# A change to a kernel

A Trainium2 kernel in Tile. Each change is traced through the code before it is run; then its result is given, and at the end why.

## The inputs

From the reference program:

~~~python
D_MODEL = 1024
BATCH = 1
SEQ = 1024
DEPTH = 1
DEC_BATCH = 8
DEC_SEQ = 8
PAST_LEN = 8192
PAGE_SIZE = 128
D_MIX = D_MODEL
D_A = D_MIX // 2
D_B = D_MIX - D_A
HEAD_A = 128
H_A = D_A // HEAD_A
DK = HEAD_A
DV = HEAD_A
HEAD_B = 128
H_B = D_B // HEAD_B
CHUNK_A = 64
CHUNK_B = 128
D_IN = 4 * D_A + 3 * D_B
EPS = 1e-6
kernel_name = "hymba_hgrn2_chunkmlp_step"
_first_inputs = setup_inputs
_narrow_inputs = setup_inputs
_drawn_inputs = setup_inputs
def setup_inputs(seed: int = 0) -> dict:
    key = jax.random.key(seed)
    ks = jax.random.split(key, 14)
    f32 = jnp.float32
    x_prompt = jax.random.normal(ks[0], (BATCH, SEQ, D_MODEL), f32)
    x_sample = jax.random.normal(ks[1], (DEC_BATCH, DEC_SEQ, D_MODEL), f32)
    state_hgrn = 0.3 * jax.random.normal(ks[2], (DEPTH, DEC_BATCH, H_A, DK, DV), f32)
    norm_g = 1.0 + 0.02 * jax.random.normal(ks[3], (DEPTH, D_MODEL), f32)
    w_in = jax.random.normal(ks[4], (DEPTH, D_MODEL, D_IN), f32) * D_MODEL ** -0.5
    lb_logits = 0.5 * jax.random.normal(ks[5], (DEPTH + 1, D_A), f32)
    hgrn_norm_g = 1.0 + 0.02 * jax.random.normal(ks[6], (DEPTH, D_A), f32)
    sgu_ln_g = 1.0 + 0.02 * jax.random.normal(ks[7], (DEPTH, D_B), f32)
    sgu_ln_b = 0.02 * jax.random.normal(ks[8], (DEPTH, D_B), f32)
    w_s = jax.random.normal(ks[9], (DEPTH, H_B, CHUNK_B, CHUNK_B), f32) * CHUNK_B ** -0.5
    b_s = 1.0 + 0.1 * jax.random.normal(ks[10], (DEPTH, H_B, CHUNK_B), f32)
    w_out = jax.random.normal(ks[11], (DEPTH, D_MIX, D_MODEL), f32) * D_MIX ** -0.5
    final_norm_g = 1.0 + 0.02 * jax.random.normal(ks[12], (D_MODEL,), f32)
    return {"x_prompt": x_prompt, "x_sample": x_sample, "state_hgrn": state_hgrn,
            "norm_g": norm_g, "w_in": w_in, "lb_logits": lb_logits,
            "hgrn_norm_g": hgrn_norm_g, "sgu_ln_g": sgu_ln_g, "sgu_ln_b": sgu_ln_b,
            "w_s": w_s, "b_s": b_s, "w_out": w_out, "final_norm_g": final_norm_g}
def setup_inputs(seed=0):
    import zlib
    import numpy as np
    out = dict(_first_inputs(seed))
    spreads = {}
    factors = {}
    for name, (base, spread) in spreads.items():
        noise = np.random.default_rng([zlib.crc32(name.encode()), seed]).standard_normal(out[name].shape)
        drawn = base * np.exp(spread * noise) if base else spread * noise
        out[name] = __import__('jax').numpy.asarray(drawn.astype(out[name].dtype))
    for name, factor in factors.items():
        out[name] = (out[name] * factor).astype(out[name].dtype)
    return out
def setup_inputs(seed=0):
    out = dict(_narrow_inputs(seed))
    wider = {'hgrn_norm_g': 8.4, 'sgu_ln_g': 3.18, 'sgu_ln_b': 3.33, 'final_norm_g': 3.25}
    for name, times in wider.items():
        mean = out[name].mean()
        out[name] = (mean + times * (out[name] - mean)).astype(out[name].dtype)
    return out
def setup_inputs(seed=0):
    import zlib
    import numpy as np
    out = dict(_drawn_inputs(seed))
    spreads = {}
    factors = {}
    for name, (base, spread) in spreads.items():
        noise = np.random.default_rng([zlib.crc32(name.encode()), seed]).standard_normal(out[name].shape)
        drawn = base * np.exp(spread * noise) if base else spread * noise
        out[name] = __import__('jax').numpy.asarray(drawn.astype(out[name].dtype))
    for name, factor in factors.items():
        out[name] = (out[name] * factor).astype(out[name].dtype)
    return out
~~~

## The kernel

This version passes the check below. Parts that the changes do not touch are left out, as marked.

~~~python
from collections import deque
from contextlib import ExitStack
import numpy as np
import concourse.bass as bass
import concourse.tile as tile
from concourse import mybir
from concourse._compat import with_exitstack
F32 = mybir.dt.float32
F32R = mybir.dt.float32r
AF = mybir.ActivationFunctionType
ALU = mybir.AluOpType
AX = mybir.AxisListType
PSUM = bass.MemoryType.PSUM
P = 128
D = 1024
KD = 8
SEQ = 1024
NB = 8
NS = 64
T = SEQ + NS
NH = 4
NT = 9
EPS = 1e-6
HALVES = (slice(0, 512), slice(512, 1024))
SPLIT = 4
GELU_C = 0.044715
GELU_S = 2.0 * 0.7978845608028654 * GELU_C
GROUPS = ((0, 384, 3), (384, 768, 3), (768, 1088, 2))
Q_COL, F_COL, I_COL, ZA_COL, U_COL, V_COL, ZB_COL = (512 * j for j in range(7))
def build_consts():
    parts, cols, at = [], {}, 0
    def put(name, a):
        nonlocal at
        full = np.zeros((P, a.shape[1]), np.float32)
        full[: a.shape[0]] = a
        parts.append(full)
        cols[name] = (at, at + a.shape[1])
        at += a.shape[1]
    s = np.arange(P)[:, None]
    sl = s % 32
    def versions(block, sub, t):
        n = block // sub
        out = []
        for b in range(32 // block):
            for gap in range(1, n):
                for j in range(gap, n):
                    for r in range(sub):
                        out.append((b * block + j * sub + r, b * n + j - gap))
        return out
    def level(block, sub):
        ls = versions(block, sub, None)
        return np.concatenate([(sl // sub == blk) for _, blk in ls], axis=1)
# ... lines 53 to 55 left out
    for gap in (1, 2, 3):
        for b in range(8):
            for r in range(gap, 4):
                m1.append(sl == 4 * b + r - gap)
    m1 = np.concatenate([diag] + m1, axis=1)
    half = np.concatenate([(sl < 16)] * 16, axis=1)
    put("mask", np.concatenate([m1, level(16, 4), half], axis=1))
    m4 = np.concatenate([(sl // 4 == 2 * b) for b in range(4) for _ in range(4)], axis=1)
    put("mask_s", np.concatenate([m1, m4], axis=1))
    put("blk", (s // 32 == np.arange(P)[None, :] // 32))
    put("triu", (np.arange(P)[None, :] >= s))
    put("seq", (s // 8 == np.arange(8)[None, :]))
    put("seq2", (s % 64 // 8 == np.arange(8)[None, :]))
    put("four", np.broadcast_to((np.arange(P)[None, :] // 32 == np.arange(P)[None, :] % 32 // 8), (P, P)))
    put("rep", (np.arange(64)[None, :] % 8 == s)[:8])
    return np.concatenate(parts, axis=1), cols
CONSTS, CCOL = build_consts()
@with_exitstack
def trunk(ctx, tc, x_prompt, x_sample, state, w_in, ln_g, ln_b, b_s, w_out, final_g, xt_prompt, xt_sample, gcols, cols12,
          wst_s, consts, y_prompt, y_sample, st_prompt, st_sample, vc_prompt, vc_sample):
    nc = tc.nc
    V, S, G, PE = nc.vector, nc.scalar, nc.gpsimd, nc.tensor
    GATE, BLK, LOW = V, G, V
    mmul = PE.matmul
    xp = x_prompt[0]
    xs = x_sample.rearrange("b t d -> (b t) d")
    yp = y_prompt[0]
    ys = y_sample.rearrange("b t d -> (b t) d")
    win = w_in[0]
    wout = w_out[0]
    tiles = [(i * P, P) for i in range(8)] + [(SEQ, NS)]
    ctx.enter_context(tc.manual_schedule(engines={mybir.EngineType.PE}))
    keep = ctx.enter_context(tc.tile_pool(name="keep", bufs=1))
    wst = ctx.enter_context(tc.tile_pool(name="wst", bufs=2))
    we = ctx.enter_context(tc.tile_pool(name="we", bufs=3, side="right"))
    hpool = tc.alloc_tile_pool(name="hpool", bufs=1, side="right")
    psm = ctx.enter_context(tc.tile_pool(name="psm", bufs=3, space=PSUM))
    pss = ctx.enter_context(tc.tile_pool(name="pss", bufs=1, space=PSUM))
    psx = ctx.enter_context(tc.tile_pool(name="psx", bufs=3, space=PSUM))
    def bank(pool, name):
        return pool.tile([P, 512], F32, tag=pool.name, name=name)
    def mult(o, a, b, eng=V):
        eng.tensor_tensor(o, a, b, op=ALU.mult)
    idt = keep.tile([P, P], F32, name="idt")
    cst = keep.tile([P, CONSTS.shape[1] - P], F32, name="cst")
    def const(name):
        a, b = CCOL[name]
        return cst[:, a - P:b - P]
    half_c = keep.tile([P, 8], F32, name="half_c")
    euler = keep.tile([P, 8], F32, name="euler")
    vm = keep.tile([P, 8, 9 * P], F32, name="vm")
    vis = keep.tile([P, 512], F32, name="vis")
    hT = hpool.tile([P, 2, KD, T], F32R, name="hT")
    col12 = keep.tile([P, 12], F32, name="col12")
    lb = keep.tile([P, NH], F32, name="lb")
    lb1 = keep.tile([P, NH], F32, name="lb1")
    qs = keep.tile([P, 8, 80], F32, name="qs")
    fs = keep.tile([P, NH, NS], F32, name="fs")
    ks = keep.tile([P, NH, NS], F32, name="ks")
    zs = keep.tile([P, NH, NS], F32, name="zs")
    wtm = tc.alloc_tile_pool(name="wtm", bufs=8, reuse_waits="tile")
    px = tc.alloc_tile_pool(name="px", bufs=1, reuse_waits="tile")
    hs = wtm.tile([P, KD, 2, NS], F32R, tag="hs", bufs=1, name="hs")
    ones = vm[:, 4, 7 * P:8 * P]
    RAW = (0, 1, 8)
    xcols, xrows, rms = {}, {}, {}
    def scratch(b):
        return vm[:, 4:8, 256 * b:256 * b + 256].rearrange("p h (j t) -> p h j t", j=2)
    def load_cols(i, k0=0, k1=KD, by=nc.sync, place=None):
        n = tiles[i][1]
        if place is not None:
            xcols[i] = at = scratch(place)
            src = (xt_prompt[i] if i < 8 else xt_sample).rearrange("p (h j) t -> p h j t", j=2)
            for h in range(4):
                by.dma_start(at[:, h, :, :n], src[:, h])
            return
        if i not in xcols:
            xcols[i] = px.tile([P, KD, P], F32, tag="xc", bufs=3, name=f"xc{i}")
        by.dma_start(xcols[i][:, k0:k1, :n], (xt_prompt[i] if i < 8 else xt_sample)[:, k0:k1])
    xcols[8] = vm[:, 4:8, 6 * P:7 * P].rearrange("p h (j t) -> p h j t", j=2)
    def load_sample(k0, k1):
        nc.sync.dma_start(vm[:, 4 + k0 // 2:4 + k1 // 2, 6 * P:7 * P],
                          xt_sample[:, k0:k1].rearrange("p (h j) t -> p h (j t)", j=2))
    def col(i, k):
        xc = xcols[i]
        return xc[:, k // 2, k % 2] if len(xc.shape) == 4 else xc[:, k]
    def load_rows(i, place=None):
        t0, n = tiles[i]
        src = xp[t0:t0 + n] if i < 8 else xs
        if place is None:
            xrows[i] = px.tile([P, D], F32, tag="xt", bufs=2, name=f"xt{i}")
        else:
            xrows[i] = vm[:, 0:4, 256 * place:256 * place + 256]
            src = src.rearrange("t (h c) -> t h c", h=4)
        nc.sync.dma_start(xrows[i][:n], src)
        if i == 8:
            nc.sync.dma_start(xrows[i][NS:], src)
    def rsqrt_mean(out, ss, n_cols, count, rows=P):
        G.tensor_scalar(out, ss, 1.0 / count, EPS, op0=ALU.mult, op1=ALU.add)
        G.tensor_tensor(out, out, half_c[:rows, :n_cols], op=ALU.pow)
    gcol = keep.tile([P, KD], F32, name="gcol")
    nc.scalar.dma_start(gcol, gcols)
    warm = px.tile([P, D], F32, tag="xs", bufs=2, name="warm")[:, :P]
    V.memset(warm, 0.0)
# ... lines 160 to 163 left out
    def warm_up(times):
        for _ in range(times):
            mmul(wps[:, :P], lhsT=warm, rhs=warm, start=True, stop=True)
    warm_up(10)
    def raw_parts(i, k):
        t0, n = tiles[i]
        return [hT[:, j, k, t0:t0 + n] if i < 8 else hs[:, k, j] for j in range(2)]
    def raw_high(i, k, eng=None):
        hi, n = raw_parts(i, k)[0], tiles[i][1]
        if eng:
            eng.tensor_scalar(hi, col(i, k)[:, :n], gcol[:, k:k + 1], None, op0=ALU.mult)
            return
        S.activation(hi, col(i, k)[:, :n], AF.Copy, scale=gcol[:, k:k + 1])
    def raw_low(i, k):
        hi, lo = raw_parts(i, k)
        V.scalar_tensor_tensor(lo, col(i, k)[:, :tiles[i][1]], gcol[:, k:k + 1], hi.bitcast(F32), op0=ALU.mult, op1=ALU.subtract)
    def rms_x(i):
        n = P
        ss = px.tile([P, 1], F32, name=f"ss{i}")
        x = xrows.pop(i)[:n]
        S.activation(x, x, AF.Square, accum_out=ss[:n])
        rsqrt_mean(ss[:n], ss[:n], 1, D, n)
        rms[i] = ss
        yield
    spread = {}
    def diag_x(i):
        n = tiles[i][1]
        dg = vm[:, 5 + len(spread) % 3, 7 * P:7 * P + n]
        G.tensor_scalar(dg[:n], idt[:n, :n], rms[i][:n], None, op0=ALU.mult)
        spread[i] = dg
    def spread_x(i):
        n = tiles[i][1]
        ps = bank(psx, f"rb{i}")[:, :n]
        mmul(ps, lhsT=ones[:n], rhs=spread[i][:n], start=True, stop=True)
        spread[i] = ps
    def norm_x(i):
        t0, n = tiles[i]
        ps = spread[i]
        xn = px.tile([P, KD, P], F32, tag="xs", bufs=2, name=f"xn{i}")[:, :, :n]
        hi, lo = (hT[:, j, :, t0:t0 + n] if i < 8 else hs[:, :, j] for j in range(2))
        for b in range(2):
            c = slice(4 * b, 4 * b + 4)
            for k in range(4 * b, 4 * b + 4):
                V.scalar_tensor_tensor(xn[:, k], col(i, k)[:, :n], gcol[:, k:k + 1], ps, op0=ALU.mult, op1=ALU.mult)
                yield
            S.activation(hi[:, c], xn[:, c], AF.Copy)
        for b in range(2):
            c = slice(4 * b, 4 * b + 4)
            V.tensor_tensor(lo[:, c], xn[:, c], hi[:, c].bitcast(F32), op=ALU.subtract)
            yield
        if i == 8:
            for j in range(2):
                nc.sync.dma_start(hT[:, j, :, t0:t0 + n].bitcast(F32), hs[:, :, j].bitcast(F32))
    wparts = {}
    def load_wtm(col, ks, place):
        st = place[0].tile([P, KD, P], F32, tag=place[1], name=f"wst{col}_{ks[0]}").rearrange("p k e -> p (k e)").rearrange(
            "p (j c) -> p j c", j=2)
        for k in ks:
            hi = wtm.tile([P, 512], F32R, tag="wth", name=f"wth{col}_{k}")
            lo = wtm.tile([P, 512], F32R, tag="wtl", name=f"wtl{col}_{k}")
            wparts[col, k] = (hi, lo, st[:, k % 2])
        return st
    def fetch_wtm(col, st, ks, by=nc.sync):
        src = win[ks[0] * P:(ks[-1] + 1) * P, col:col + 512].rearrange("(j p) c -> p j c", p=P)
        by.dma_start(st[:, ks[0] % 2:ks[0] % 2 + len(ks)], src)
    def high_wtm(col, k):
        hi, lo, st = wparts[col, k]
        S.activation(hi, st, AF.Copy)
    def low_wtm(col, k, eng):
        hi, lo, st = wparts[col, k]
        eng.tensor_tensor(lo, st, hi.bitcast(F32), op=ALU.subtract)
        wparts[col, k] = (hi, lo)
    def tm_part(ps, col, i, ks):
        t0, n = tiles[i]
        for k in ks:
            wh, wl = wparts[col, k]
            h, l = (hT[:, j, k, t0:t0 + n] if i < 8 else hs[:, k, j] for j in range(2))
            if i < 8:
                pairs = ((h, wh), (l, wh), (h, wl))
            else:
                pairs = ((hs[:, k].rearrange("p j t -> p (j t)"), wh), (h, wl))
            for p, (a, w) in enumerate(pairs):
                m = P if p == 0 else n
                mmul(ps[:m], lhsT=a, rhs=w, start=(k == 0 and p == 0), stop=(k == 7 and p == len(pairs) - 1),
                     skip_group_check=i == 8)
    def tm_group(col, i):
        ps = bank(psm, f"tm{col}_{i}")
        tm_part(ps, col, i, range(KD))
        return ps
    def folded(a, b, ps, scale=1.0):
        S.activation(a, ps, AF.Copy, scale=scale)
        nc.sync.dma_start(b[:NS], a[NS:])
        nc.sync.dma_start(b[NS:], a[:NS])
    fold = []
    def evac_i(i, ps):
        if i in RAW and i < 8:
            S.activation(vm[:, 0:4, i * P:i * P + P], ps.rearrange("p (h e) -> p h e", h=NH), AF.Copy, scale=rms[i])
        elif i < 8:
            S.activation(vm[:, 0:4, i * P:i * P + P], ps.rearrange("p (h e) -> p h e", h=NH), AF.Copy)
        else:
            t = px.tile([P, 2, 512], F32, tag="xs", bufs=2, name="ifold")
            folded(t[:, 0], t[:, 1], ps, rms[i])
            fold.append(lambda: V.tensor_tensor(vis, t[:, 0], t[:, 1], op=ALU.add))
    seq = [2, 3, 4, 5, 6, 7]
    places = [(we, "weh")] * 3 + [(we, "wel")] * 3
    s01 = load_wtm(I_COL, (0, 1), places[0])
    with tc.manual_schedule(engines={mybir.EngineType.Activation, mybir.EngineType.SP}):
        fetch_wtm(I_COL, s01, (0,))
        load_cols(0, 0, 2)
        load_cols(1, 0, 2, nc.scalar)
        fetch_wtm(I_COL, s01, (1,))
        load_sample(0, 4)
        load_cols(0, 2, 4)
        load_cols(1, 2, 4)
        fetch_wtm(I_COL, load_wtm(I_COL, (2, 3), places[1]), (2, 3))
        load_cols(0, 4, KD)
        load_cols(1, 4, KD)
        S.activation(lb, half_c[:, 0:NH], AF.Sigmoid)
        load_sample(4, KD)
        fetch_wtm(I_COL, load_wtm(I_COL, (4, 5), places[2]), (4, 5))
        nc.sync.dma_start(idt, consts[:, 0:P])
        fetch_wtm(I_COL, load_wtm(I_COL, (6, 7), places[3]), (6, 7))
        load_rows(2)
        load_cols(2)
        load_rows(0, place=2)
        load_rows(3)
        load_cols(3, place=1)
        load_rows(1, place=3)
        load_rows(8, place=1)
        nc.sync.dma_start(cst, consts[:, P:])
        nc.sync.dma_start(col12, cols12)
        load_rows(4)
        load_cols(4, place=2)
    ps0, ps1, ps8 = bank(psm, "tmi0"), bank(psm, "tmi1"), bank(psm, "tmi8")
    A = {mybir.EngineType.DVE, mybir.EngineType.Activation, mybir.EngineType.Pool}
    with tc.manual_schedule(engines=A):
        for k in range(KD):
            if k == 0:
                high_wtm(I_COL, k)
            raw_high(0, k)
            if k:
                high_wtm(I_COL, k)
            raw_high(8, k)
            raw_high(1, k, G)
            if k == 7:
                list(rms_x(2))
                diag_x(2)
                list(rms_x(0))
            raw_low(0, k)
            low_wtm(I_COL, k, V)
            raw_low(1, k)
            raw_low(8, k)
            tm_part(ps0, I_COL, 0, (k,))
            tm_part(ps1, I_COL, 1, (k,))
            if k == 7:
                spread_x(2)
            tm_part(ps8, I_COL, 8, (k,))
        list(norm_x(2))
        list(rms_x(3))
        diag_x(3)
        evac_i(0, ps0)
        list(rms_x(1))
        evac_i(1, ps1)
        list(rms_x(8))
        evac_i(8, ps8)
        makes = {2: (4,), 3: (5,), 4: (6,), 5: (7,)}
        diags = {2: (4, 0), 3: (5,), 4: (6, 1), 5: (7, 8)}
        spreads = {2: (3,), 3: (4, 0), 4: (5,), 5: (6, 1), 6: (7, 8)}
        evacs = {}
        cols = {2: (5, 0), 4: (6, 1), 5: (7, None)}
        redo = None
        for a, i in enumerate(seq):
            ps = bank(psx if i == 2 else psm, f"tmi{i}")
            tm_part(ps, I_COL, i, range(2))
            for j in spreads.get(i, ()):
                spread_x(j)
            tm_part(ps, I_COL, i, range(2, KD))
            if i in cols:
                load_cols(cols[i][0], place=cols[i][1])
            if {2: 5, 3: 6, 4: 7}.get(i):
                load_rows({2: 5, 3: 6, 4: 7}[i])
            new = spreads.get(i, ())
            for j in makes.get(i, ()):
                list(rms_x(j))
            for j in diags.get(i, ()):
                diag_x(j)
            if new:
                list(norm_x(new[0]))
            for j, p in evacs.pop(i, ()):
                evac_i(j, p)
            if redo is not None:
                list(redo)
                redo = None
            if new[1:]:
                redo = norm_x(new[1])
                for _ in range(4):
                    next(redo)
            if i == 3:
                fold.pop()()
            evacs[seq[a + 1] if a + 1 < len(seq) else None] = ((i, ps),)
        evac_i(*evacs[None][0])
    for b, place in enumerate((places[4], places[5], places[0], places[1])):
        fetch_wtm(V_COL, load_wtm(V_COL, (2 * b, 2 * b + 1), place), (2 * b, 2 * b + 1))
    for k in range(KD):
        high_wtm(V_COL, k)
        low_wtm(V_COL, k, G if k in (3, 6) else V)
    px.release()
    pv_ = tc.alloc_tile_pool(name="pv", bufs=1, reuse_waits="tile")
    bsB = pv_.tile([P, NH, P], F32, name="bsB")
    lnB = [pv_.tile([P, 512], F32, name=f"lnB{j}") for j in range(2)]
    WT = pv_.tile([P, NH, P], F32, name="WT")
    WTs = pv_.tile([NS, NH, NB, 8], F32, name="WTs")
    ws = pv_.tile([P, NH, P], F32, tag="va", bufs=2, name="ws")
    nc.scalar.dma_start(ws, wst_s)
    nc.scalar.dma_start(bsB, b_s[0].rearrange("h t -> (h t)").partition_broadcast(P).rearrange("p (h t) -> p h t", h=NH))
    nc.scalar.dma_start(lnB[0], ln_g[0].partition_broadcast(P))
    nc.scalar.dma_start(lnB[1], ln_b[0].partition_broadcast(P))
    def small_setup_1():
        l0, l1 = col12[:, 0:4], col12[:, 4:8]
        m = pv_.tile([P, NH], F32, name="lbm")
        e = pv_.tile([P, 2, NH], F32, name="lbe")
        V.tensor_tensor(m, l0, l1, op=ALU.max)
        V.tensor_tensor(e[:, 0], l0, m, op=ALU.subtract)
        V.tensor_tensor(e[:, 1], l1, m, op=ALU.subtract)
        ef = e.rearrange("p a b -> p (a b)")
        G.tensor_tensor(ef, euler, ef, op=ALU.pow)
        V.tensor_tensor(m, e[:, 0], e[:, 1], op=ALU.add)
        V.reciprocal(m, m)
        mult(lb, e[:, 0], m)
        V.tensor_scalar(lb1, lb, -1.0, 1.0, op0=ALU.mult, op1=ALU.add)
        mult(WT, ws, const("triu").unsqueeze(1).to_broadcast([P, NH, P]))
    def small_setup_2():
        ps = bank(psx, "psws")
        pv = ps[:NS, :32].rearrange("p (h t) -> p h t", h=NH)
        w8 = pv_.tile([8, NH, 8], F32, name="w8")
        V.tensor_copy(w8, WT[0:8, :, 0:8])
        mmul(ps[:NS, :32], lhsT=const("rep")[:8], rhs=w8.rearrange("p h t -> p (h t)"), start=True, stop=True)
        for h in range(NH):
            mult(WTs[:, h], pv[:, h].unsqueeze(1).to_broadcast([NS, NB, 8]),
                 const("seq")[:NS].unsqueeze(2).to_broadcast([NS, NB, 8]))
    vns = {}
    def evac_v(i, ps):
        n = tiles[i][1]
        if i == 8:
            fa, fb = (pv_.tile([P, 512], F32, name=f"vfold{j}") for j in range(2))
            folded(fa, fb, ps)
            src = fb[:n]
            V.tensor_tensor(src, fa[:n], fb[:n], op=ALU.add)
        else:
            src = ps[:n]
        a = pv_.tile([P, 512], F32, tag="va", bufs=2, name=f"va{i}")[:n]
        vn = pv_.tile([P, 512], F32, tag="vg", bufs=4, name=f"vg{i}")[:n]
        S.activation(a, src, AF.Square)
        V.scalar_tensor_tensor(a, a, 1.0 / GELU_C, src, op0=ALU.add, op1=ALU.mult)
        S.activation(a, a, AF.Sigmoid, scale=GELU_S)
        mult(vn, a, src)
        st = pv_.tile([P, 6], F32, tag="bst", bufs=2, name=f"bst{i}")[:n]
        mv = pv_.tile([P, 2], F32, tag="bmv", bufs=2, name=f"bmv{i}")[:n]
        rs = pv_.tile([P, 1], F32, tag="brs", bufs=2, name=f"brs{i}")[:n]
        V.bn_stats(st, vn)
        V.bn_aggr(mv, st)
        rsqrt_mean(rs, mv[:, 1:2], 1, 1.0, n)
        V.tensor_scalar(vn, vn, mv[:, 0:1], rs, op0=ALU.subtract, op1=ALU.mult)
        mult(vn, vn, lnB[0][:n])
        V.tensor_tensor(vn, vn, lnB[1][:n], op=ALU.add)
        if i == 7:
            nc.sync.dma_start(vc_prompt.rearrange("a b t h e -> (a b t) (h e)"), vn)
# ... lines 431 to 433 left out
    def mix(i):
        t0, n = tiles[i]
        vn = vns.pop(i)
        ps = bank(psx, f"mix{i}")
# ... lines 438 to 441 left out
        if i < 8:
            V.tensor_tensor(vm[:, 4:8, t0:t0 + n], pv, bsB, op=ALU.add)
        else:
            for h in range(NH):
                V.tensor_tensor(vm[:, 4 + h, t0:t0 + n].rearrange("p (b t) -> p b t", b=NB),
                                pv[:, h].rearrange("p (b t) -> p b t", b=NB),
                                bsB[:, h, 0:8].unsqueeze(1).to_broadcast([P, NB, 8]), op=ALU.add)
    order = []
    for h in range(NH):
# ... lines 451 to 453 left out
    col_of = {"f": F_COL, "q": Q_COL, "u": U_COL, "zb": ZB_COL, "za": ZA_COL}
    e_tiles = list(dict.fromkeys((kind, h) for kind, h, _ in order))
    wes = {}
    def load_we():
        if not e_tiles:
            return []
        kind, h = e_tiles.pop(0)
        col = col_of[kind] + P * h
        hi = we.tile([P, KD, P], F32R, tag="weh", name=f"weh{kind}{h}")
        lo = we.tile([P, KD, P], F32R, tag="wel", name=f"wel{kind}{h}")
        wes[kind, h] = (hi, lo)
        halves = []
        for b in range(2):
            st = wst.tile([P, 4, P], F32, tag="wst", name=f"wes{kind}{h}_{b}")
            nc.sync.dma_start(st, win[b * 512:(b + 1) * 512, col:col + P].rearrange("(k p) e -> p k e", p=P))
            halves.append((hi[:, 4 * b:4 * b + 4], lo[:, 4 * b:4 * b + 4], st))
        return halves
    def split_we(hi, lo, st, eng=G):
        S.activation(hi, st, AF.Copy)
        yield
        eng.tensor_tensor(lo, st, hi.bitcast(F32), op=ALU.subtract)
        yield
    def et_part(ps, kind, h, g, ks):
        a, b, _ = GROUPS[g]
        hi, lo = wes[kind, h]
        for k in ks:
            for p, (wt, j) in enumerate(((hi, 0), (hi, 1), (lo, 0))):
                mmul(ps[:, :b - a], lhsT=wt[:, k], rhs=hT[:, j, k, a:b], start=(k == 0 and p == 0), stop=(k == 7 and p == 2))
    def et_group(kind, h, g):
        ps = bank(psm, f"{kind}{h}_{g}")
        et_part(ps, kind, h, g, range(KD))
        return ps
    vseq = [2, 3, 8, 4, 5, 6, 7, 0, 1]
    mixes = {3: (2,), 4: (3,), 6: (4,), 7: (5,), 8: (8, 6), 9: (7,), 10: (0,), 11: (1,)}
    for a, i in enumerate(vseq):
        ps = tm_group(V_COL, i)
        if a in (0, 2):
            (small_setup_1, None, small_setup_2)[a]()
        for j in mixes.get(a, ()):
            mix(j)
        evac_v(i, ps)
        if a >= 7:
            for a in load_we():
                list(split_we(*a))
    for a in load_we():
        list(split_we(*a))
    first = []
    for a in range(3):
        first.append(et_group(*order[a]))
        mix(mixes[9 + a][0])
    pv_.release()
    wtm.release()
    pw = ctx.enter_context(tc.tile_pool(name="pw", bufs=1, reuse_waits="tile"))
    pe = ctx.enter_context(tc.tile_pool(name="pe", bufs=1, reuse_waits="tile"))
    ph = tc.alloc_tile_pool(name="ph", bufs=1, reuse_waits="tile")
    def sigmoid(ps, scale=1.0, src=None):
        n = ps.shape[1]
        sg = pe.tile([P, 384], F32, tag="sg", bufs=3, name="sg")[:, :n]
        S.activation(sg, ps if src is None else src, AF.Sigmoid, scale=scale)
        return sg
    units = {}
    born = deque()
    def evac_f(h, g, ps):
# ... lines 517 to 519 left out
        fk = ph.tile([P, 2, 384], F32, tag="fk", bufs=3, name=f"fk{h}_{g}")
        f, k = fk[:, 0, :n], fk[:, 1, :n]
        units[h, g] = (f, k)
        yield
        V.tensor_scalar(f, sg[:, :n], lb1[:, h:h + 1], lb[:, h:h + 1], op0=ALU.mult, op1=ALU.add)
        yield
        S.activation(k, f, AF.Copy, bias=1.0, scale=-1.0)
        if g == 2:
            V.tensor_scalar(fs[:, h], sg[:, n:], lb1[:, h:h + 1], lb[:, h:h + 1], op0=ALU.mult, op1=ALU.add)
            yield
            S.activation(ks[:, h], fs[:, h], AF.Copy, bias=1.0, scale=-1.0)
    def evac_q(h, g, ps):
# ... lines 532 to 534 left out
        qv = ph.tile([P, 12, 80], F32, tag="qv1", bufs=3, name=f"qv1_{h}_{g}")
        born.append(Unit(h, g, qv, *units.pop((h, g))))
        if (h, g) == (NH - 1, 2):
            born.append(Sample())
        yield
        by32 = lambda ap: ap.rearrange("p (b t) -> p b t", t=32)
        mult(qv[:, :n // 32, 0:32], by32(ps[:, :n]), by32(sg[:, :n]))
        yield
# ... lines 543 to 545 left out
    def evac_u(h, g, ps):
        a, b, _ = GROUPS[g]
        ps = ps[:, :b - a]
        x2 = pe.tile([P, 384], F32, tag="sg", bufs=3, name="x2")[:, :b - a]
        S.activation(x2, ps, AF.Square)
        yield
        V.scalar_tensor_tensor(x2, x2, 1.0 / GELU_C, ps, op0=ALU.add, op1=ALU.mult)
        yield
        sg = sigmoid(ps, GELU_S, x2)
# ... lines 555 to 558 left out
        yield
        m = vm[:, 4 + h, a:b]
        mult(m, m, sg, GATE)
        yield
    def evac_zb(h, g, ps):
        a, b, _ = GROUPS[g]
        ps = ps[:, :b - a]
        sg = sigmoid(ps)
        yield
        mult(sg, sg, ps)
        yield
        m = vm[:, 4 + h, a:b]
        mult(m, m, sg, GATE)
        yield
    gated, turned = {}, {}
    def evac_za(h, g, ps):
# ... lines 575 to 579 left out
        yield
        m = vm[:, h, a:a + n]
        if g == 2:
            mult(zs[:, h], sg[:, n:], ps[:, n:b - a])
# ... lines 584 to 586 left out
        if g == 2:
            gated[h] = True
            if h in turned:
                mult(vm[:, h, SEQ:T], vm[:, h, SEQ:T], zs[:, h])
                yield
    evac = {"f": evac_f, "q": evac_q, "u": evac_u, "zb": evac_zb, "za": evac_za}
    def level1(q1, f, k, k4, nblk):
        f4 = f.rearrange("p (b r) -> p b r", r=4)
        n4 = f4.shape[1]
        p2 = ph.tile([P, 192], F32, tag="p2", name="p2")[:, :2 * n4].rearrange("p (b r) -> p b r", r=2)
        a4 = ph.tile([P, 96], F32, tag="a4", name="a4")[:, :n4]
# ... lines 598 to 626 left out
    def level1_scores(d, pv, nc2):
        bc = lambda a, b, r: umask[:, a:b].rearrange("p (b r) -> p b r", r=r).unsqueeze(1).to_broadcast(
            [P, nc2, (b - a) // r, r])
        mult(d, pv[:, :, 0:32], mask[:, 0:32].unsqueeze(1).to_broadcast([P, nc2, 32]))
        yield
        d4 = d.rearrange("p c (b r) -> p c b r", r=4)
        for a, b, r in ((32, 56, 3), (56, 72, 2), (72, 80, 1)):
            V.copy_predicated(d4[:, :, :, 4 - r:4], bc(a, b, r), pv[:, :, a:b].rearrange("p c (b r) -> p c b r", r=r))
            yield
    states, plan = {}, {}
    class Unit:
        def __init__(self, h, g, qv, f, k):
            self.h, self.g, self.qv, self.f, self.k = h, g, qv, f, k
            self.t0, _, self.nch = GROUPS[g]
            self.n = 128 * self.nch
            self.c0 = self.t0 // P
            s = 3 * NH * h + 4 * g + 6
            self.window = (s - 4, s)
            self.todo, self.per = self.factors(), ((8, 4), (8, 4), (8, 4), (8, 4))
            for lag, stage in enumerate((self.scores, self.keys, self.updates, self.outputs, None, self.turn)):
                if stage:
                    plan.setdefault(s + lag, []).append(stage)
        def new(self, tag, cols, bufs=1):
            return ph.tile([P, cols], F32, tag=tag, bufs=bufs, name=f"{tag}_{self.h}_{self.g}")
        def factors(self):
# ... lines 652 to 656 left out
            q4 = new("qv4", 24 * 28).rearrange("p (b c) -> p b c", c=28)[:, :nb16]
            q4v = q4[:, :, 0:16].rearrange("p (b two) (m r) -> p b two m r", two=2, r=4)
            q4w = q4[:, :, 0:16].rearrange("p b (m r) -> p b m r", r=4)
            fw = self.f.rearrange("p (b m r) -> p b m r", m=4, r=4)
# ... lines 661 to 664 left out
            for r, src in enumerate(versions):
                for two in range(2):
                    mult(q4v[:, :, two, :, r], src[:, :, 4 * two:4 * two + 4, 0], fb[:, :, 4 * two:4 * two + 4, 0])
                    yield
            mult(a8, a4b[:, :, 0:4:2], a4b[:, :, 1:4:2])
# ... lines 670 to 719 left out
            a = a32.rearrange("p (c j) -> p c j", j=4)
            seg = lambda o: q32[:, :, o:o + 32]
            ab = lambda j: a[:, :, j:j + 1].to_broadcast([P, nch, 32])
            a64 = new("a64", 6)[:, :2 * nch].rearrange("p (c j) -> p c j", j=2)
            a96 = new("a96", 3)[:, :nch]
# ... lines 725 to 753 left out
        def scores(self):
            n, nch = self.n, self.nch
            q4, q16, q32 = self.q4, self.q16, self.q32
            ps = pss.tile([P, 1024], F32, tag="pss", name=f"sc{self.h}_{self.g}")
            pv = ps[:, :256 * nch].rearrange("p (c x) -> p c x", c=nch)
            for c in range(nch):
                o = lambda j, lo, hi: pv[32 * j:32 * j + 32, c, lo:hi]
                w = lambda k, j: k[:, 128 * c + 32 * j:128 * c + 32 * j + 32]
                for j in range(4):
                    mmul(o(j, 0, 80), lhsT=w(self.k, j), rhs=self.qv[:, 4 * c + j], start=True, stop=True)
# ... lines 764 to 775 left out
            d = ph.tile([P, 3, 32], F32, tag="d", bufs=2, name=f"d{self.h}_{self.g}")[:, :nch]
# ... lines 777 to 802 left out
        def updates(self):
            h, g, nch = self.h, self.g, self.nch
            ps = bank(psx, f"u{h}_{g}")
            for c in range(nch):
                mmul(ps[:, c * P:c * P + P], lhsT=self.kt[:, c * P:c * P + P], rhs=vm[:, h, (self.c0 + c) * P:(self.c0 + c + 1) * P],
                     start=True, stop=True)
            yield
            sn = ph.tile([P, 3, P], F32, tag="S", bufs=2, name=f"S{h}_{g}")
            prev = states.get(h)
            self.s_in = [prev]
            for c in range(nch):
# ... lines 814 to 816 left out
                else:
                    V.scalar_tensor_tensor(sn[:, c], prev, self.a128[:, c:c + 1], u, op0=ALU.mult, op1=ALU.add)
                prev = sn[:, c]
                self.s_in.append(prev)
                yield
            states[h] = prev
            if g == 2:
                nc.sync.dma_start(st_prompt[0, 0, h], prev)
        def outputs(self):
            h, g, n, nch = self.h, self.g, self.n, self.nch
            ps = bank(psx, f"o{h}_{g}")
            for c in range(nch):
                o = ps[:, c * P:c * P + P]
                s0 = self.s_in[c]
                mmul(o, lhsT=self.st[:, c].rearrange("p j t -> p (j t)"), rhs=vm[:, h, (self.c0 + c) * P:(self.c0 + c + 1) * P],
                     start=True, stop=s0 is None)
                if s0 is not None:
# ... lines 834 to 847 left out
        def turn(self):
            h, n = self.h, self.n
            ps = bank(psx, f"ot{h}_{self.g}")
            for c in range(self.nch):
                PE.transpose(ps[:, c * P:c * P + P], self.on[:, c * P:c * P + P], idt)
            yield
            S.activation(vm[:, h, self.t0:self.t0 + n], ps[:, :n], AF.Copy, scale=col12[:, 8 + h:9 + h])
            yield
    class Sample:
        def __init__(self):
            s = 3 * NH * (NH - 1) + 4 * 2 + 6 + 3
            self.window = (s - 3, s)
            self.todo, self.per = self.factors(), ((8, 4), (8, 4), (8, 4))
            plan.setdefault(s, []).append(self.scores)
            for j in range(6):
                plan.setdefault(s + 1 + j, []).append(lambda j=j: self.step(j))
        def new(self, tag, cols, bufs=1, dtype=F32):
            return ph.tile([P, cols], dtype, tag=tag, bufs=bufs, name=f"s_{tag}")
        def factors(self):
# ... lines 867 to 897 left out
            vh = new("k16", 512, dtype=F32R)
            S.activation(vh, vis, AF.Copy)
            V.tensor_tensor(vh[NS:], vis[NS:], vh[NS:].bitcast(F32), op=ALU.subtract)
            yield
            self.vh = vh
            yield from self.queries(0)
            yield from self.values(0)
        def scores(self):
            both = pss.tile([P, 1024], F32, tag="pss", name="s_sc")
            pv = both[:, :192].rearrange("p (c x) -> p c x", c=2)
            self.po = both[:, 512:]
            for p in range(2):
                w = lambda k, j: k[:, 128 * p + 32 * j:128 * p + 32 * j + 32]
                for j in range(4):
                    mmul(pv[32 * j:32 * j + 32, p, 0:80], lhsT=w(self.k, j), rhs=qs[:, 4 * p + j], start=True, stop=True)
# ... lines 913 to 924 left out
            d = ph.tile([P, 3, 32], F32, tag="d", bufs=2, name="s_d")[:, :2]
# ... lines 926 to 931 left out
            mult(self.st, d.unsqueeze(2).to_broadcast([P, 2, 4, 32]), blk.unsqueeze(1).to_broadcast([P, 2, 4, 32]), BLK)
            V.tensor_tensor(kl[:NS], ps[:NS], kh[:NS].bitcast(F32), op=ALU.subtract)
            yield
            self.kh, self.kl = kh, kl
        def load(self, p):
            for hh in range(2):
                for x in range(2):
                    tag, bufs, n = ("qv1", 3, 960) if hh == 0 else ("ring", 4, 512)
                    if (p, hh, x) == (1, 0, 1):
                        tag, bufs, n = "on", 1, 512
                    s0 = ph.tile([P, n], F32, tag=tag, bufs=bufs, name=f"s0_{p}{hh}{x}")[:, :512].rearrange(
                        "p (b v) -> p b v", b=4)
                    nc.sync.dma_start(s0, state[0, 4 * x:4 * x + 4, 2 * p + hh].rearrange("b k v -> k b v"))
                    self.s0[2 * p + hh, x] = s0
        def queries(self, p):
            qm = ph.tile([P, 672], F32, tag="qv32", name=f"qm_{p}")[:, :512].rearrange("p (j b t) -> p j b t", j=4, b=4)
            four = const("four").rearrange("p (b t) -> p b t", b=4)
            for j in range(4):
                mult(qm[:, j], self.q8[:, 128 * p + 32 * j:128 * p + 32 * j + 32].unsqueeze(1).to_broadcast([P, 4, 32]), four, BLK)
                yield
            self.qm[p] = qm
        def values(self, h):
            for x in range(2):
                vb = ph.tile([P, 4, P], F32R, tag="fk", bufs=3, name=f"vb_{h}_{x}")
                mult(vb, self.vh[:, h * P:h * P + P].bitcast(F32).unsqueeze(1).to_broadcast([P, 4, P]),
                     const("seq2")[:, 4 * x:4 * x + 4].unsqueeze(2).to_broadcast([P, 4, P]))
                self.vb[h, x] = vb
                yield
        def step(self, j):
            after = []
            if j in (0, 3):
                self.rows(j // 3)
            if j in (1, 2, 3, 4):
                after.append(self.state(j - 1))
                next(after[-1])
            if j == 5:
                after.append(self.turn())
                next(after[-1])
            yield
            if j == 4:
                after.append(self.outputs())
            for a in after:
                yield from a
            if j == 1:
# ... lines 976 to 979 left out
        def rows(self, p):
            po, qm = self.po[:, p * P:p * P + P], self.qm[p]
            for j in range(4):
                h = 2 * p + j // 2
                mmul(po[32 * j:32 * j + 32], lhsT=self.st[:, p, j], rhs=vis[:, h * P:h * P + P], start=True, stop=False)
            for b in range(4):
                for j in range(4):
                    mmul(po[32 * j:32 * j + 32], lhsT=qm[:, j, b], rhs=self.s0[2 * p + j // 2, j % 2][:, b], start=False,
                         stop=b == 3)
        def state(self, h):
            pus = []
            for x in range(2):
# ... lines 992 to 994 left out
                mmul(pu, lhsT=self.kl[:, h * P:h * P + P], rhs=vf, start=False, stop=True)
                pus.append(pu)
            yield
            for x, pu in enumerate(pus):
                four = slice(4 * x, 4 * x + 4)
                s0 = self.s0[h, x]
                for b in range(4):
                    V.scalar_tensor_tensor(s0[:, b], s0[:, b], self.a8[:, NB * h + 4 * x + b:NB * h + 4 * x + b + 1],
                                           pu[:, b * P:b * P + P], op0=ALU.mult, op1=ALU.add)
                    yield
                nc.sync.dma_start(st_sample[0, four, h].rearrange("b k v -> k b v"), s0)
        def outputs(self):
            on = self.new("k32", 256)
            ss = self.new("oss", 3, 2)[:, :2]
            for p in range(2):
                S.activation(on[:, p * P:p * P + P], self.po[:, p * P:p * P + P], AF.Square, accum_out=ss[:, p:p + 1])
            rsqrt_mean(ss, ss, 2, P)
            yield
            for p in range(2):
                S.activation(on[:, p * P:p * P + P], self.po[:, p * P:p * P + P], AF.Copy, scale=ss[:, p:p + 1])
            self.on = on
            yield
        def turn(self):
# ... lines 1018 to 1021 left out
            for h in range(NH):
                o, g = ps[:, h * NS:h * NS + NS], col12[:, 8 + h:9 + h]
                turned[h] = True
                if h in gated:
                    V.scalar_tensor_tensor(vm[:, h, SEQ:T], o, g, zs[:, h], op0=ALU.mult, op1=ALU.mult)
                else:
                    V.tensor_scalar(vm[:, h, SEQ:T], o, g, None, op0=ALU.mult)
                yield
    def round_robin(threads):
        threads = [t for t in threads if t is not None]
        while threads:
            for t in list(threads):
                try:
                    next(t)
                except StopIteration:
                    threads.remove(t)
    def share(unit, n):
        for _ in range(n):
            try:
                next(unit.todo)
            except StopIteration:
                unit.todo = None
                return
            yield
    def quota(m, part):
        while born and (m >= born[0].window[1] or born[0].todo is None):
            assert born[0].todo is None
            born.popleft()
        if not born or m < born[0].window[0]:
            return None
        unit = born[0]
        if part == 1 and m == unit.window[1] - 1:
            return share(unit, 999)
        return share(unit, unit.per[m - unit.window[0]][part])
    wo = {}
    def load_wo(k, pool=None, stage=None):
        if k == 4:
            hi, lo = (pw.tile([P, D], F32R, name=f"wo{j}{k}") for j in range(2))
        elif k < 4 or k == 7:
            hi, lo = (pool.tile([P, D], F32R, name=f"wo{j}{k}") for j in range(2))
        else:
            hi, lo = (we.tile([P, KD, P], F32R, tag=t, name=f"{t}_o{k}").rearrange("p k e -> p (k e)") for t in ("weh", "wel"))
        wo[k] = (hi, lo)
        halves = []
        for b in range(2):
            c = slice(512 * b, 512 * b + 512)
            st = stage() if stage else wst.tile([P, 512], F32, tag="wst", name=f"wos{k}_{b}")
            nc.sync.dma_start(st, wout[k * P:(k + 1) * P, c])
            halves.append((hi[:, c], lo[:, c], st))
        return halves
    firsts = []
    def split_first():
        firsts.extend(we.tile([P, KD, P], F32R, tag=t, name=f"mf{t}").rearrange("p k e -> p (k e)").rearrange(
            "p (k t) -> p k t", k=4) for t in ("weh", "wel"))
        hi, lo = firsts
        for t in range(2):
            c = slice(t * P, t * P + P)
            S.activation(hi[:, :, c], vm[:, 4:8, c], AF.Copy)
            yield
            V.tensor_tensor(lo[:, :, c], vm[:, 4:8, c], hi[:, :, c].bitcast(F32), op=ALU.subtract)
            yield
    splits = deque()
    groups = list(first)
    B = {mybir.EngineType.DVE, mybir.EngineType.Activation, mybir.EngineType.Pool}
    with tc.manual_schedule(engines=B):
        for m in range(len(order) + 1):
            stages = [stage() for stage in plan.get(m, ())]
            if 3 <= m < len(order):
                kind, h, g = order[m]
                ps = bank(psm, f"{kind}{h}_{g}")
                groups.append(ps)
                et_part(ps, kind, h, g, range(SPLIT))
            for stage in stages:
                next(stage)
            if 3 <= m < len(order):
                et_part(ps, kind, h, g, range(SPLIT, KD))
            if m < len(order) and order[m][2] == 2:
                splits.extend((m + 1, a) for a in load_we())
            if m in (48, 53, 59):
                splits.extend((m + 1, a) for a in load_wo(4 + (48, 53, 59).index(m)))
            ready = []
            if m:
                kind, h, g = order[m - 1]
                ready.append(evac[kind](h, g, groups[m - 1]))
                next(ready[0])
            round_robin(ready + [quota(m, 0)])
            late = []
            if splits and splits[0][0] <= m:
                late.append(split_we(*splits.popleft()[1], LOW))
            if m == 57:
                late.append(split_first())
            round_robin(stages + [quota(m, 1)] + late)
    while born:
        assert born.popleft().todo is None
    while splits:
        list(split_we(*splits.popleft()[1], LOW))
    assert max(plan) <= len(order)
    ph.release()
    pc1 = ctx.enter_context(tc.tile_pool(name="pc1", bufs=1, reuse_waits="tile"))
    split = {}
    def split_wo(k, pool, stage=None):
        for a in load_wo(k, pool, stage):
            list(split_we(*a, V))
    def split_01():
        t = pc1.tile([P, 2, 8, P], F32R, tag="mhl", bufs=2, name="mhl01").rearrange("p j k t -> p j (k t)").rearrange(
            "p j (k t) -> p j k t", k=4)
        S.activation(t[:, 0], vm[:, 0:4, 0:2 * P], AF.Copy)
        V.tensor_tensor(t[:, 1], vm[:, 0:4, 0:2 * P], t[:, 0].bitcast(F32), op=ALU.subtract)
        for i in range(2):
            c = slice(i * P, i * P + P)
            split[i] = lambda j, k, c=c: t[:, j, k, c] if k < 4 else firsts[j][:, k - 4, c]
    def split_m(i):
        t0, n = tiles[i]
        t = pc1.tile([P, 2, 8, P], F32R, tag="mhl", bufs=2, name=f"mhl{i}")
# ... lines 1136 to 1148 left out
    pc = tc.alloc_tile_pool(name="pc", bufs=1, side="right", reuse_waits="tile")
    cseq = [0, 1, 2, 3, 8, 4, 5, 6, 7]
    xrs = {}
    def load_r(i):
        t0, n = tiles[i]
        xr = pc.tile([P, D], F32, tag="xr", bufs=2, name=f"xr{i}")
        nc.sync.dma_start(xr[:n], xp[t0:t0 + n] if i < 8 else xs)
        xrs[i] = xr
    split_01()
    for k in range(4):
        split_wo(k, pc, lambda: pc1.tile([P, 512], F32, tag="wos", bufs=6, name="wos"))
    load_r(0)
    fgB = pc.tile([P, D], F32, name="fgB")
# ... lines 1162 to 1177 left out
    def finish(i, parts):
        t0, n = tiles[i]
        xr = xrs.pop(i)
        r = pc.tile([P, D], F32, tag="r", bufs=2, name=f"r{i}")
        junk = pc.tile([P, 512], F32, tag="junk", bufs=2, name=f"junk{i}")
        ss = pc.tile([P, 4], F32, tag="fss", bufs=2, name=f"fss{i}")
        for j, (ps, c) in enumerate(parts):
            w = c.stop - c.start
            V.tensor_tensor(r[:n, c], ps[:n, :w], xr[:n, c], op=ALU.add)
            if i == 8:
                fa = pc.tile([P, 512], F32, tag="junk", bufs=2, name=f"cfa{j}")
# ... lines 1189 to 1202 left out
        for lo, hi, act in ((0, 320, False), (640, 1024, True), (320, 640, False)):
# ... lines 1204 to 1215 left out
    for some in (korder[:2], korder[2:3], korder[3:4], korder[4:]):
# ... lines 1217 to 1231 left out
_INS = ["x_prompt", "x_sample", "state_hgrn", "w_in", "sgu_ln_g", "sgu_ln_b", "b_s", "w_out", "final_norm_g"]
def laid_out(a):
    return {
        "xt_prompt": a["x_prompt"][0].reshape(8, P, KD, P).transpose(0, 3, 2, 1),
        "xt_sample": a["x_sample"].reshape(NS, KD, P).transpose(2, 1, 0),
        "gcols": a["norm_g"][0].reshape(KD, P).T,
        "cols12": np.concatenate([a["lb_logits"].reshape(8, P), a["hgrn_norm_g"].reshape(NH, P)]).T,
        "wst_s": a["w_s"][0].transpose(2, 0, 1),
        "consts": CONSTS,
    }
_OUTS = [(1, SEQ, D), (NB, 8, D), (1, 1, NH, P, P), (1, NB, NH, P, P), (1, 1, P, NH, P), (1, NB, 8, NH, P)]
def kernel(**inputs):
# ... lines 1244 to 1249 left out
    for name, a in given.items():
        a = np.ascontiguousarray(a)
        arrays[f"in_{name}"] = a
        args.append(nc.dram_tensor(f"in_{name}", a.shape, mybir.dt.from_np(a.dtype), kind="ExternalInput").ap())
    for i, shape in enumerate(_OUTS):
        args.append(nc.dram_tensor(f"out_{i}", shape, F32, kind="ExternalOutput").ap())
# ... lines 1256 to 1260 left out
~~~

## The check

Each version is built for the chip and then run in the instruction-level simulator with its race detector on. The run must end, and the outputs must be finite and agree with the reference within bounds. A version can fail by a data race, a semaphore race, a deadlock, NaN or inf, wrong values, a read of memory that it has not written, or a refusal by the build. The simulator fills memory that was never written with NaN and refuses most reads of bytes that still belong to an earlier tile. Tile gives a tile its slot at its first write; tiles of one tag take their slots in the order in which the code first writes them, while other ready work may be reordered; a deadlock over slots is found when the kernel is built.

## Change 1, to the kernel above

~~~diff
--- before.py
+++ after.py
@@ -201,16 +201,19 @@
         ps = spread[i]
         xn = px.tile([P, KD, P], F32, tag="xs", bufs=2, name=f"xn{i}")[:, :, :n]
         hi, lo = (hT[:, j, :, t0:t0 + n] if i < 8 else hs[:, :, j] for j in range(2))
-        for b in range(2):
-            c = slice(4 * b, 4 * b + 4)
-            for k in range(4 * b, 4 * b + 4):
-                V.scalar_tensor_tensor(xn[:, k], col(i, k)[:, :n], gcol[:, k:k + 1], ps, op0=ALU.mult, op1=ALU.mult)
+        half = (slice(0, 4), slice(4, 8))
+        def low(c):
+            V.tensor_tensor(lo[:, c], xn[:, c], hi[:, c].bitcast(F32), op=ALU.subtract)
+        for k in range(KD):
+            V.scalar_tensor_tensor(xn[:, k], col(i, k)[:, :n], gcol[:, k:k + 1], ps, op0=ALU.mult, op1=ALU.mult)
+            if k % 4 == 3:
+                S.activation(hi[:, half[k // 4]], xn[:, half[k // 4]], AF.Copy)
+            yield
+            if k == 5:
+                low(half[0])
                 yield
-            S.activation(hi[:, c], xn[:, c], AF.Copy)
-        for b in range(2):
-            c = slice(4 * b, 4 * b + 4)
-            V.tensor_tensor(lo[:, c], xn[:, c], hi[:, c].bitcast(F32), op=ALU.subtract)
-            yield
+        low(half[1])
+        yield
         if i == 8:
             for j in range(2):
                 nc.sync.dma_start(hT[:, j, :, t0:t0 + n].bitcast(F32), hs[:, :, j].bitcast(F32))
@@ -261,9 +264,10 @@
         elif i < 8:
             S.activation(vm[:, 0:4, i * P:i * P + P], ps.rearrange("p (h e) -> p h e", h=NH), AF.Copy)
         else:
-            t = px.tile([P, 2, 512], F32, tag="xs", bufs=2, name="ifold")
-            folded(t[:, 0], t[:, 1], ps, rms[i])
-            fold.append(lambda: V.tensor_tensor(vis, t[:, 0], t[:, 1], op=ALU.add))
+            a, b = vm[:, 4:6, 512:768], vm[:, 6:8, 512:768]
+            two = lambda x: x.rearrange("p (h c) -> p h c", h=2)
+            folded(a, b, two(ps), rms[i])
+            fold.append(lambda: V.tensor_tensor(two(vis), a, b, op=ALU.add))
     seq = [2, 3, 4, 5, 6, 7]
     places = [(we, "weh")] * 3 + [(we, "wel")] * 3
     s01 = load_wtm(I_COL, (0, 1), places[0])
@@ -285,8 +289,8 @@
         fetch_wtm(I_COL, load_wtm(I_COL, (6, 7), places[3]), (6, 7))
         load_rows(2)
         load_cols(2)
+        load_rows(3)
         load_rows(0, place=2)
-        load_rows(3)
         load_cols(3, place=1)
         load_rows(1, place=3)
         load_rows(8, place=1)
@@ -308,28 +312,24 @@
             if k == 7:
                 list(rms_x(2))
                 diag_x(2)
-                list(rms_x(0))
+                list(rms_x(3))
+                diag_x(3)
             raw_low(0, k)
             low_wtm(I_COL, k, V)
             raw_low(1, k)
             raw_low(8, k)
+            if k == 7:
+                spread_x(2)
             tm_part(ps0, I_COL, 0, (k,))
             tm_part(ps1, I_COL, 1, (k,))
-            if k == 7:
-                spread_x(2)
             tm_part(ps8, I_COL, 8, (k,))
         list(norm_x(2))
-        list(rms_x(3))
-        diag_x(3)
+        list(rms_x(0))
         evac_i(0, ps0)
-        list(rms_x(1))
-        evac_i(1, ps1)
-        list(rms_x(8))
-        evac_i(8, ps8)
         makes = {2: (4,), 3: (5,), 4: (6,), 5: (7,)}
         diags = {2: (4, 0), 3: (5,), 4: (6, 1), 5: (7, 8)}
         spreads = {2: (3,), 3: (4, 0), 4: (5,), 5: (6, 1), 6: (7, 8)}
-        evacs = {}
+        evacs = {2: ((1, ps1),), 3: ((8, ps8),)}
         cols = {2: (5, 0), 4: (6, 1), 5: (7, None)}
         redo = None
         for a, i in enumerate(seq):
@@ -350,17 +350,20 @@
             if new:
                 list(norm_x(new[0]))
             for j, p in evacs.pop(i, ()):
+                if j in RAW:
+                    list(rms_x(j))
                 evac_i(j, p)
             if redo is not None:
                 list(redo)
                 redo = None
             if new[1:]:
                 redo = norm_x(new[1])
-                for _ in range(4):
+                for _ in range(5):
                     next(redo)
-            if i == 3:
+            if i == 5:
                 fold.pop()()
-            evacs[seq[a + 1] if a + 1 < len(seq) else None] = ((i, ps),)
+            after = seq[a + 1] if a + 1 < len(seq) else None
+            evacs[after] = evacs.get(after, ()) + ((i, ps),)
         evac_i(*evacs[None][0])
     for b, place in enumerate((places[4], places[5], places[0], places[1])):
         fetch_wtm(V_COL, load_wtm(V_COL, (2 * b, 2 * b + 1), place), (2 * b, 2 * b + 1))
~~~

### Trace

1. Hunks in the diff's order.
 - `norm_x`: the first lo subtract moves to after k=5, while the second stays at the end; hT/hs and xn (tag "xs") keep their indices.
 - `evac_i(8)`: the fold buffers leave tag "xs" for `vm[:, 4:6, 512:768]` and `vm[:, 6:8, 512:768]`.
 - Load list: `load_rows(3)` moves before `load_rows(0, place=2)` (tag "xt", bufs 2).
 - k==7: `rms_x(3)`/`diag_x(3)` replace `rms_x(0)`, and `spread_x(2)` moves ahead on PE.
 - After the k loop: `rms_x(0)` moves here, while the evacuations of ps1 and ps8 move into the loop through `evacs`.
 - Loop: `rms_x(j)` runs for RAW tiles before their evacuation, redo takes 5 steps, the fold runs at i==5, and `evacs[after]` appends.

2. `norm_x`, n=128. Trips k=0..3 write xn[:,0..3]; at k=3 ACT writes hi[:,0:4] before the yield. Trips k=4 and 5 follow, then `low(half[0])` reads xn[:,0:4] and hi[:,0:4], both written. At k=7 ACT writes hi[:,4:8], then `low(half[1])`. Yields are 8+1+1 = 10, as before (8+2). Five `next(redo)` calls stop after k=4, inside the generator, so no StopIteration escapes; `list(redo)` then runs k=5 onward. Every lo half is written once, before the tile-8 DMA that copies hs to hT.

3. Who else holds `vm[:, 4:8, 512:768]`? `load_cols(4, place=2)` fills exactly that area through `scratch(2)`. Its readers are the eight V operations of `norm_x(4)`. At i=3, `new = (4, 0)`, so `list(norm_x(new[0]))` is emitted before `evacs.pop(3)` yields tile 8. The ACT write is later in trace order than those reads, so Tile places a wait on V. The column data is no longer needed.

4. What writes there between i=3 and the fold at i=5? `load_cols(5, place=0)` covers columns 0:256, `load_cols(6, place=1)` covers 256:512, and tile 7 uses px. Diagonals and `ones` use 896:1024, and xcols[8] uses 768:896. `evac_i` of tiles 2 to 4 writes heads 0:4 only. The area stays intact until the fold, and `mix(4)`/`mix(5)` write it only in the later V phase, as tracked accesses of the same tile.

5. Shapes: `two(ps)` is [128,2,256], as are `a` and `b`. `b[:NS]` from `a[NS:]` moves [64,2,256], with the partition in dim 0 on both sides. The two DMAs write b rows 0..63 and 64..127, so the V add reads all 128 rows written. `two(vis)` keeps h-major order, 512 columns, so vis holds the same values as before. The activation reads fp32 PSUM on ACT and writes SBUF, which the Trainium skill (PSUM page) allows.

6. Row scratch: xrows[0] is `vm[:, 0:4, 512:768]`, xrows[1] 768:1024, xrows[8] 256:512. `rms_x(0)` now follows `norm_x(2)`; the first writer of 512:768 in heads 0:4 is `evac_i(4)` at i=5. `rms_x(1)` runs at i=2, ahead of tiles 6 and 7. Could `evac_i(2)` overwrite xrows[8] too early? After i=2, `evacs[3]` becomes `((8, ps8), (2, ps))`; tile 8 is first, so `rms_x(8)` reads and squares its rows before `evac_i(2)` writes 256:384. `evac_i(3)` comes at i=4.

7. Is each rms made before its diagonal? rms[3] is made at k=7 and diag_x(3) follows it. rms[0] exists before the loop, for diags[2]. rms[1] is made at i=2, for diags[4]; rms[8] at i=3, for diags[5]. The diag order stays 2,3,4,0,5,6,1,7,8, so slots `5 + len(spread) % 3` are 5,6,7,5,6,... With `diag_x(3)` emitted before `spread_x(2)`, slot 6 and slot 5 differ. `RAW` covers 0, 1, 8, and tile 0 goes through the explicit call, so no `xrows.pop` repeats.

8. "xt" slots: rows 2 and 3 fill both; row 4 waits for `rms_x(2)`, row 5 for `rms_x(3)`. SP reaches `load_rows(4)` only after the idt, weight, row and column loads, so ACT at k=7 waits for nothing behind it. Row 5 is requested at i=2, after `rms_x(3)` at k=7. No cycle there.

9. "xs" without ifold: warm, xn2, xn3, xn4, xn0, xn5, xn6, xn1, xn7, xn8 on two slots. xn5 takes the slot of xn4, finished at i=3; xn6 finds those of xn5 and xn0 finished at i=4; xn7 takes that of xn6; xn8 finds those of xn7 and xn1 finished at i=6 before its redo begins. No tile waits on a later operation of its own engine.

10. psm has three banks: ps0, ps1, ps8. tmi3 needs `evac_i(0)`, before the loop; tmi4 needs `evac_i(1)`, emitted at i=2; tmi5 needs `evac_i(8)`, emitted at i=3; tmi6 needs tmi3, evacuated at i=4. Each release is emitted an iteration before the PE group that wants it, or earlier. `evac_i(1)` on ACT follows `norm_x(3)`, which needs `spread_x(3)`, on PE ahead of tmi3. It closes.

11. psx: rb2, tmi2, rb3, then rb4 and rb0 at i=3. If rb0 reuses the bank of tmi2, PE stops there until `evac_i(2)`, which on ACT now stands behind `rms_x(8)` and `evac_i(8)`. Do these need a PE operation after `spread_x(0)`? ps8 was finished at k=7; `rms_x(8)` needs Pool behind `rms_x(5)` and `diag_x(5)`, whose slot 6 was read by `spread_x(3)` at i=2. The vm area was last read by `norm_x(4)`, which needs rb4, issued before rb0. Byte-exact, no cycle. Only an interval-coarse tracker would tie `a` (head 4 from column 512 to head 5 column 768) to `ones` in head 4, columns 896:1024, read by `spread_x(0)`. The printed lines do not show such coarseness, so this remains a small risk.

12. `spread_x(2)` ahead of `tm_part(ps0, ..., (7,))`: it needs `diag_x(2)` on Pool and `ones`, whose setup lies in omitted lines ahead of the loop. It uses its own bank, so the open groups of ps0, ps1 and ps8 keep their bits. `rms_x(2)`, `rms_x(3)` and their diagonals wait on DMAs and on ACT/Pool order, not on V's later raw_low.

13. Last trip: at i=7 `after` is None and `evacs[None] = ((7, ps),)`, so `evac_i(*evacs[None][0])` takes tile 7. The fold list holds one closure at i=5, added at i=3. Nothing is left unevacuated.

14. No fault follows from the printed lines. The riskiest new access is the ACT write of the tile-8 fold into xcols[4]'s area, closed by `list(norm_x(new[0]))` standing before `evacs.pop(i, ())`. The remaining doubt is the rb0 wait in step 11. The forecast is a pass.

Verdict before the run: it passes the check (chance of passing: 80 in 100).

### Result

The version passed the check.

## Why change 1 passed

A near version deadlocked:

~~~text
DeadlockException: Deadlock detected!
Tile xn5_503 (needed by I-504, InstTensorScalarPtr from kernel.py::208) is waiting for a slot of tag 'xs' of pool 'px' (bufs=2); all of that tag's slots are held by ifold_452, xn0_457.
Tile wth2560_0_675 (needed by I-698, InstActivation from kernel.py::234) is waiting for a slot of tag 'wth' of pool 'wtm' (bufs=8); all of that tag's slots are held by wth1024_0_118, wth1024_1_120, wth1024_2_134, wth1024_3_136, wth1024_4_144, wth1024_5_146, wth1024_6_151, wth1024_7_153.
[cut]
~~~

From that version to this one:

~~~diff
--- before.py
+++ after.py
@@ -265,7 +265,8 @@
             S.activation(vm[:, 0:4, i * P:i * P + P], ps.rearrange("p (h e) -> p h e", h=NH), AF.Copy)
         else:
-            t = px.tile([P, 2, 512], F32, tag="xs", bufs=2, name="ifold")
-            folded(t[:, 0], t[:, 1], ps, rms[i])
-            fold.append(lambda: V.tensor_tensor(vis, t[:, 0], t[:, 1], op=ALU.add))
+            a, b = vm[:, 4:6, 512:768], vm[:, 6:8, 512:768]
+            two = lambda x: x.rearrange("p (h c) -> p h c", h=2)
+            folded(a, b, two(ps), rms[i])
+            fold.append(lambda: V.tensor_tensor(two(vis), a, b, op=ALU.add))
     seq = [2, 3, 4, 5, 6, 7]
     places = [(we, "weh")] * 3 + [(we, "wel")] * 3
~~~

The easiest place to break was tag "xs" (bufs=2) once the fold moved to `if i == 5:`. At i=3, `list(norm_x(new[0]))` completes xn4, tile 8 is evacuated, then `redo = norm_x(new[1])` writes only part of xn0. At i=4, `list(norm_x(new[0]))` for xn5 comes before `list(redo)`, so xn0 still holds its slot. xn5 therefore needs xn4's.

The line that keeps it right is `a, b = vm[:, 4:6, 512:768], vm[:, 6:8, 512:768]`: tile 8's fold takes no "xs" slot.

The near version's `t = px.tile([P, 2, 512], F32, tag="xs", bufs=2, name="ifold")` took it. The message names xn5_503 waiting while ifold_452 and xn0_457 hold both slots. Both releases stand behind xn5 on the manually ordered vector engine: xn0's rest in `list(redo)`, ifold's add at i=5. The rule comes from the message and from the order in the code. The wait of wth2560_0_675 is likely a consequence, since the remaining `tm_part` reads of the wth1024 tiles cannot be reached.

The kernel before the change kept ifold in "xs" safely: it was evacuated before the loop, xn3 and xn4 used xn2's and xn3's slots, xn0 used xn4's, and the add ran at i=3, before xn5.

Reusing vm is sound because `norm_x(4)` has read xcols[4] before `evac_i(8, ps8)` is emitted.

On a chip. No chip run of this version is shown, and a pass in the simulator leaves that open.

The trace in hindsight. Step 9 decided it: "xn5 takes the slot of xn4, finished at i=3". With ifold added to its list, that slot is gone, which is exactly the near version's message. Steps 3 and 4 close the price of the move, the reuse of columns 512:768.

Recounted: ten yields in `norm_x`, five `next(redo)` ending after k=4, diagonals in slots 5,6,7,5,6, and three psm banks each evacuated at least one iteration before reuse.

Step 14 ranked the vm overwrite as riskiest, while the slot count was the tighter place. Step 12 rested on left-out lines for `ones`. Step 11's coarse tracker was a guess; the successful build settles that no such cycle arises here.

To carry over. When a consumer is delayed in a manually ordered loop, list the tiles of its tag in first-write order and check that no operation that releases a new tile's slot stands behind that tile on a manually ordered engine; if the buffer is moved out of the tag, check the last reader of its new place and that nothing else writes there before the delayed consumer.
